# A change to a kernel

A Trainium2 kernel in raw Bass. Each change is traced through the code before it is run; then its result is given, and at the end why.

## The inputs

From the reference program:

~~~python
D_MODEL = 1024
BATCH = 1
SEQ = 1024
DEPTH = 1
D_MIX = D_MODEL
SB_HEADS = 8
SB_HEAD_DIM = 64
SB_WIDTH = SB_HEADS * SB_HEAD_DIM
GLA_HEADS = 4
GLA_DK = 64
GLA_DV = 128
GLA_KW = GLA_HEADS * GLA_DK
GLA_VW = GLA_HEADS * GLA_DV
GLA_GATE_RANK = 16
GLA_GATE_TAU = 16.0
GLA_CHUNK = 64
Q_BLOCK = 128
D_IN = 3 * SB_WIDTH + 2 * GLA_KW + 2 * GLA_VW + GLA_GATE_RANK
N_GROUPS = 4
EXPERTS_PER_GROUP = 8
N_EXPERTS = N_GROUPS * EXPERTS_PER_GROUP
TOP_K = 2
D_FF_EXPERT = 512
MOE_BLOCK = 128
RMS_EPS = 1e-6
kernel_name = "hymba_stickbreak_gla_hiermoe"
_drawn_inputs = setup_inputs
def setup_inputs(seed: int = 0) -> dict:
    key = jax.random.key(seed)
    ks = jax.random.split(key, 16)
    f32 = jnp.float32
    nrm = lambda k, shape, s: jax.random.normal(k, shape, f32) * s
    return {
        "x": nrm(ks[0], (BATCH, SEQ, D_MODEL), 1.0),
        "ln1_g": 1.0 + nrm(ks[1], (DEPTH, D_MODEL), 0.02),
        "w_in": nrm(ks[2], (DEPTH, D_MODEL, D_IN), D_MODEL ** -0.5),
        "gla_gate_w2": nrm(ks[3], (DEPTH, GLA_GATE_RANK, GLA_KW), GLA_GATE_RANK ** -0.5),
        "gla_gate_b": nrm(ks[4], (DEPTH, GLA_KW), 0.1),
        "gla_norm_g": 1.0 + nrm(ks[5], (DEPTH, GLA_VW), 0.02),
        "w_out": nrm(ks[6], (DEPTH, D_MIX, D_MODEL), D_MIX ** -0.5),
        "ln2_g": 1.0 + nrm(ks[7], (DEPTH, D_MODEL), 0.02),
        "w_group": nrm(ks[8], (DEPTH, D_MODEL, N_GROUPS), D_MODEL ** -0.5),
        "b_group": nrm(ks[9], (DEPTH, N_GROUPS), 0.01),
        "w_expert": nrm(ks[10], (DEPTH, D_MODEL, N_EXPERTS), D_MODEL ** -0.5),
        "b_expert": nrm(ks[11], (DEPTH, N_EXPERTS), 0.01),
        "exp_w_gate": nrm(ks[12], (DEPTH, N_EXPERTS, D_MODEL, D_FF_EXPERT), D_MODEL ** -0.5),
        "exp_w_up": nrm(ks[13], (DEPTH, N_EXPERTS, D_MODEL, D_FF_EXPERT), D_MODEL ** -0.5),
        "exp_w_down": nrm(ks[14], (DEPTH, N_EXPERTS, D_FF_EXPERT, D_MODEL), D_FF_EXPERT ** -0.5),
        "ln_f_g": 1.0 + nrm(ks[15], (D_MODEL,), 0.02),
    }
def setup_inputs(seed=0):
    import zlib
    import numpy as np
    out = dict(_drawn_inputs(seed))
    spreads = {}
    factors = {'gla_norm_g': 3.27, 'b_group': 17.548, 'b_expert': 11.849, 'ln_f_g': 8.171, 'ln2_g': 3.125}
    for name, (base, spread) in spreads.items():
        noise = np.random.default_rng([zlib.crc32(name.encode()), seed]).standard_normal(out[name].shape)
        drawn = base * np.exp(spread * noise) if base else spread * noise
        out[name] = __import__('jax').numpy.asarray(drawn.astype(out[name].dtype))
    for name, factor in factors.items():
        out[name] = (out[name] * factor).astype(out[name].dtype)
    return out
~~~

## The kernel

This version passes the check below. Parts that the changes do not touch are left out, as marked.

~~~python
from contextlib import ExitStack
import numpy as np
import concourse.bass as bass
from concourse import mybir
F32 = mybir.dt.float32
F32R = mybir.dt.float32r
I32 = mybir.dt.int32
U32 = mybir.dt.uint32
ALU = mybir.AluOpType
ACT = mybir.ActivationFunctionType
X = mybir.AxisListType.X
P = 128
T = 1024
D = 1024
NT = T // P
KD = D // P
HALF = 512
NH = T // HALF
SB_HEADS, SB_DIM = 8, 64
SB_PAIRS = SB_HEADS // 2
SB_W = SB_HEADS * SB_DIM
GLA_HEADS, DK, DV = 4, 64, 128
# ... lines 23 to 37 left out
LEVELS = 7
GROUPS, PER_GROUP = 4, 8
EXPERTS = GROUPS * PER_GROUP
LOGITS = GROUPS + EXPERTS
FF = 512
KF = FF // P
CAP = 96
# ... lines 45 to 47 left out
SCALE = SB_DIM ** -0.5
INVALID = 4096
STRIDE = CAP * -(-T // CAP)
# ... lines 51 to 54 left out
        self.eng, self.sem, self.at, self.n = eng, sem, 0, 0
# ... lines 56 to 65 left out
        self.at, self.n = base + i * per, 0
# ... lines 67 to 69 left out
        self.at, self.n = base + per * times, 0
# ... lines 71 to 73 left out
def _build(nc, ctx, a):
    def sb(name, shape, dt=F32, c=ctx):
        return c.enter_context(nc.sbuf_tensor(name, shape, dt))
    front_sems, passing = [], [True]
    def sem(name, c=None):
        handle = nc.alloc_semaphore(name=name)
        if passing[0]:
            front_sems.append(handle)
        return handle
# ... lines 83 to 86 left out
    ps = ctx.enter_context(nc.psum_tensor("ps", [P, 8, HALF], F32))
# ... lines 88 to 93 left out
    eps_t = sb("eps_t", [P, 1])
# ... lines 95 to 102 left out
    k = dict(nc=nc, sb=sb, sem=sem, ps=ps, a=a, ident=ident, ones=ones, eps_t=eps_t, V=V, G=G, A=A,
             h2_dram=h2_dram, y2_dram=y2_dram, x1_dram=x1_dram, slots=slots)
    with nc.Block() as block:
        @block.gpsimd
        def _(pool):
# ... lines 108 to 111 left out
            pool.memset(eps_t[:], EPS).then_inc(made, 1)
            pool.wait_ge(made, 3)
    with ExitStack() as c0:
        cat = sb("cat", [P, KD, T], F32, c0)
        raw = sb("w_raw", [P, 2, KD, FF], F32, c0)
        high, lower = (sb(n, [P, 2, KD, FF], F32R, c0) for n in ("w_high", "w_lower"))
        wo_in = [nc.alloc_semaphore(name=f"wo_in{n}") for n in range(KD)]
        wohi, wolo = (nc.alloc_semaphore(name=n) for n in ("o_wohi", "o_wolo"))
        wo = [[x[:, kd // 4, 2 * (kd % 4):2 * (kd % 4) + 2, :].rearrange("p a n -> p (a n)") for kd in range(KD)]
              for x in (raw, high, lower)]
        wo += [wo_in, wohi, wolo]
        h_hi, h_lo = (x[:].rearrange("p a k n -> p (a k n)").rearrange("p (k n) -> p k n", k=KD) for x in (high, lower))
        in_parts = [sb(f"in_{n}", [P, 2, KD, P], F32R, c0) for n in ("hi", "lo")]
        pieces = raw[:].rearrange("p a k n -> p (a k n)").rearrange("p (j n) -> p j n", n=T)
        with ExitStack() as front:
            w = dict(raw=pieces[:, 0:3].rearrange("p j (k n) -> p j k n", n=P), v=pieces[:, 3],
                     sb_v=pieces[:, 6].rearrange("p (t n) -> p t n", n=P), sb_wT=pieces[:, 7],
                     q=pieces[:, 4:8:2], k=pieces[:, 5:8:2])
            w["in"] = [sem(f"sbw_in{j}") for j in range(3)]
# ... lines 131 to 137 stand in the diff
                stick_breaking(k, c2, h_hi, h_lo, cat, w)
            router = (sb("wr", [P, KD, LOGITS], F32, c0), sb("rb", [P, LOGITS], F32, c0), sb("g2c", [P, KD], F32, c0),
                      nc.alloc_semaphore(name="router_in"))
            with ExitStack() as c2:
                linear_attention(k, c2, h_hi, h_lo, cat, w, wo, router)
        passing[0] = False
        gf, gf_in = sb("gf", [P, D], F32, c0), sem("c_gf")
        yb = high[:].rearrange("p a k n -> p (a k n)").rearrange("p (j n) -> p j n", n=T).bitcast(F32)
        x1 = [cat[:, t] for t in range(4)] + [pieces[:, t] for t in range(4)]
        ya = [pieces[:, t] for t in range(4, NT)] + [cat[:, t] for t in range(4, NT)]
        with ExitStack() as c:
            tiles = expert_tiles(k, c, cat, raw, high, lower)
            with ExitStack() as c2:
                tables = mix_and_route(k, c2, c, cat, in_parts, tiles, wo, router, retire)
            experts(k, c, tables, tiles, in_parts, gf, gf_in, x1, ya, yb)
def bank(k, i, n=HALF, p=P):
    return k["ps"][0:p, i, 0:n]
def norm_and_turn(k, c, h_hi, h_lo, xn, w):
    nc, sb, sem, a, ident, ones, V, A = (k[n] for n in ("nc", "sb", "sem", "a", "ident", "ones", "V", "A"))
    w_raw, w_first, w_hi, w_lo, whi_done, wlo_done, projd = (w[n] for n in ("raw", "first", "hi", "lo", "hi_done", "lo_done", "projd"))
# ... lines 158 to 160 left out
    ss = sb("ss", [P, NT], F32, c)
    rms = sb("rms", [P, NT], F32, c)
    inv = sb("inv", [P, NT], F32, c)
    g1 = sb("g1", [P, KD], F32, c)
    x_in = [sem(f"x_in{t}", c) for t in range(NT)]
    g_in = sem("g_in", c)
    rms_done, xn_done = sem("rms_done", c), sem("xn_done", c)
# ... lines 168 to 171 left out
    with nc.Block() as block:
# ... lines 173 to 186 left out
        def _(act):
            A.step(act.activation(spare[:], ones[:, 0:1], ACT.Sqrt))
            for t in range(NT):
                act.wait_ge(x_in[t], 16)
                A.step(act.activation(squares[:], xt[:, t, :], ACT.Square, accum_out=ss[:, t:t + 1]))
                if t % per == per - 1:
                    part = slice(t + 1 - per, t + 1)
# ... lines 194 to 198 left out
            for n, (hf, kd) in enumerate(groups):
                act.wait_ge(turned, n + 1)
                act.activation(h_hi[:, kd, hf * HALF:(hf + 1) * HALF], bank(k, n % 4), ACT.Copy,
                               scale=g1[:, kd:kd + 1]).then_inc(hi_done, 1)
        @block.vector
        def _(dve):
            def normalize(hf):
                part = slice(hf * per, (hf + 1) * per)
# ... lines 207 to 227 left out
        def _(pe):
# ... lines 229 to 238 left out
            def project_q(first, last):
                for x in range(first, last):
# ... lines 241 to 243 left out
                    w_, h = ((w_hi, h_hi), (w_hi, h_lo), (w_lo, h_hi))[x % 3]
# ... lines 245 to 257 left out
    for kd in range(KD):
# ... lines 259 to 262 left out
def stick_breaking(k, c, h_hi, h_lo, cat, w):
    nc, sb, sem, ps, a, ident = (k[n] for n in ("nc", "sb", "sem", "ps", "a", "ident"))
    w_raw, w_hi, w_lo, w_in_s, hi_done, lo_done, projd = (w[n] for n in ("raw", "hi", "lo", "in", "hi_done", "lo_done", "projd"))
# ... lines 266 to 275 left out
     pv_done, cat_done, one, mask_made, blank_w2) = (sem(n, c) for n in names)
# ... lines 277 to 279 left out
    STEPS = SB_PAIRS * NT
# ... lines 281 to 286 left out
    z_before = [sum(len(chunks(x)) for x in range(g)) for g in range(STEPS + 1)]
# ... lines 288 to 306 left out
    with nc.Block() as block:
# ... lines 308 to 327 left out
        def _(act):
# ... lines 329 to 337 left out
            def evict(n):
# ... lines 339 to 343 left out
                scale = DK ** -0.5 if p == SB_PAIRS and j == 0 else 1.0
# ... lines 345 to 356 left out
            def scan_sigmoids(g):
# ... lines 358 to 360 left out
                for n, (s, e) in enumerate(chunks(g)):
                    c = z_before[g] + n
                    act.wait_ge(z_done, c + 1)
                    act.activation(stay[:, b, :, s:e], ps[:, 2 * (c % 2):2 * (c % 2) + 2, 0:e - s], ACT.Sigmoid,
                                   scale=-SCALE).then_inc(stay_done, 1)
            def weight_sigmoids(g, first=0, last=2):
# ... lines 367 to 369 left out
                for n, (s, e) in tuple(enumerate(chunks(g)))[first:last]:
                    c = z_before[g] + n
                    act.activation(beta[:, b, :, s:e], ps[:, 2 * (c % 2):2 * (c % 2) + 2, 0:e - s], ACT.Sigmoid,
                                   scale=SCALE).then_inc(beta_done, 1)
# ... lines 374 to 477 left out
        def _(pe):
# ... lines 479 to 495 left out
            def z(g):
                p, i = g // NT, block_of(g)
                for n, (s, e) in enumerate(chunks(g)):
# ... lines 499 to 503 left out
                    for m, (q_, k_) in enumerate(((q_hi, k_hi), (q_hi, k_lo), (q_lo, k_hi))):
                        for h in range(2):
                            rows = slice(SB_DIM * h, SB_DIM * (h + 1))
# ... lines 507 to 536 left out
            def values(g):
                p, i = g // NT, block_of(g)
                pe.wait_ge(copied, turns[g] + len(parts(g)))
                if g >= 1:
                    pe.wait_ge(cat_done, g)
# ... lines 542 to 550 left out
            pe.wait_ge(qkv_done, 5)
            pe.wait_ge(lows_done, 4)
            for g in range(STEPS + 1):
                p, n = divmod(g, NT)
                front, between, back = (part and (6 * (p + 1) + group_at[n], *part)
                                        for part in (fill[n] if p < SB_PAIRS else (None,) * 3))
                if g < STEPS:
# ... lines 558 to 561 left out
                    turn_w(g - 1, between)
                if back:
                    project_part(*back)
                if g >= 1:
# ... lines 566 to 571 stand in the diff
    w_raw, w_hi, w_lo, w_in_s, hi_done, lo_done, projd = (w[n] for n in ("raw", "hi", "lo", "in", "hi_done", "lo_done", "projd"))
    q_f, k_f, low = w["q"], w["k"], w["v"]
    wo_raw, wo_hi, wo_lo, wo_in, wohi, wolo = wo
    b_all = sb("b_all", [P, 2, T], F32, c)
    vT = sb("vT", [P, 2, T], F32, c)
    v = sb("gv", [P, NT, 2 * DV], F32, c)
# ... lines 578 to 580 left out
    s_all = sb("s_all", [P, 2, NT, P], F32, c)
    k_dec = sb("k_dec", [P, NT, P], F32, c)
    e_last = sb("e_last", [P, NT], F32, c)
    masks = sb("masks", [P, LEVELS, P // 2], F32, c)
# ... lines 585 to 594 stand in the diff
    V0, R0, Q1, K1, V1, R1 = first, first + 2, first + 4, first + 5, first + 6, first + 8
    LAST = first + 10
    def half_bank(n):
        return 4 + n % 4 if n < 4 else 4 + n % 2 if n < 8 or n in (14, 15) else n % 2
# ... lines 599 to 611 left out
    with nc.Block() as block:
# ... lines 613 to 674 left out
        def _(act):
# ... lines 676 to 701 left out
            def decays_1():
# ... lines 703 to 705 left out
                act.activation(vT[:, 1], vT[:, 1], ACT.Exp, scale=1.0 / TAU).then_inc(dec_e, 1)
                act.wait_ge(state_done, NT - 1)
                act.activation(e_last[:], b_all[:, 1, P - 1:T:P], ACT.Exp, scale=1.0 / TAU).then_inc(dec_e, 1)
            def powers(g):
                act.wait_ge(dif, 2 * g + 2)
                act.activation(e[:, g % 2], e[:, g % 2], ACT.Exp, scale=1.0 / TAU).then_inc(exp_done, 1)
            def sigmoids_1():
                act.wait_ge(cat_done, 2)
                act.wait_ge(out_done, 20)
                act.wait_ge(dif, 2 * STEPS)
                for h in range(2):
                    act.activation(b_all[:, h], gate_place(1, h), ACT.Sigmoid).then_inc(sig_done, 1)
            def squares(p, h):
                act.wait_ge(o_ready, p + 1)
                if h:
                    act.wait_ge(gated, 2 * p + 1)
                if p:
                    act.wait_ge(ql_done, STEPS)
                    act.wait_ge(kl_done, STEPS)
                o = ps[:, 2 * h:2 * h + 2, :].rearrange("p b n -> p (b n)")
                act.activation(e[:, h] if p else norm_place(0, h), o, ACT.Square).then_inc(sq_done, 1)
            def logs(p, h):
                act.wait_ge(summed, 2 * p + h + 1)
                s = sum_banks(p, h).rearrange("p b n -> p (b n)")
                act.activation(norm_place(p, h), s, ACT.Ln, bias=k["eps_t"][:], scale=1.0 / DV).then_inc(ln_done, 1)
            def roots(p, h):
                act.wait_ge(ln_done, 2 + 2 * p + h)
# ... lines 733 to 738 stand in the diff
            act.wait_ge(x_done, 4)
            A.step(act.activation(e[:], b_all[:], ACT.Abs))
            A.step(act.activation(e[:], e[:], ACT.Exp, scale=-1.0))
            act.activation(e[:], e[:], ACT.Ln, bias=1.0).then_inc(ln_done, 1)
# ... lines 743 to 793 left out
            for kd in range(SB_PAIRS):
                split_wo(kd)
            for t in range(2):
                act.activation(w_hi[:, t, 0:SB_PAIRS], cat[:, 0:SB_PAIRS, t * P:(t + 1) * P], ACT.Copy).then_inc(cathi, 1)
            sigmoids_1()
            for kd in range(SB_PAIRS, KD - 1):
                split_wo(kd)
            table_of(ACT.Ln)
# ... lines 802 to 811 stand in the diff
                dve.wait_ge(hi_done, t + 1)
                dve.tensor_tensor(w_lo[:, t % 2], w_raw[:, t % 3], w_hi[:, t % 2].bitcast(F32), ALU.subtract)\
                   .then_inc(lo_done, 1)
            def gate_0(n):
                t, hf = first + n // 2, n % 2
                place = gate_place(0, t - R0)[:, hf * HALF:(hf + 1) * HALF]
                dve.wait_ge(out_done, n + 1)
                dve.tensor_tensor(place, bank(k, half_bank(n)), place, ALU.mult).then_inc(r_done, 1)
# ... lines 820 to 822 left out
            def take_v(p, first, last):
                if p:
                    dve.wait_ge(o_ready, p)
                for n in range(first, last):
                    dve.wait_ge(vturn, 4 * p + n + 1)
                    dve.tensor_copy(v[:, 2 * n:2 * n + 2, :].rearrange("p t n -> p (t n)"),
                                    bank(k, 2 + n % 2 if p else n)).then_inc(v_done, 1)
            def exponents(g):
# ... lines 831 to 837 left out
                dve.tensor_tensor(el[:, :, 0, :], ref, bl[:, :, 0, :], ALU.subtract).then_inc(dif, 1)
                dve.tensor_tensor(el[:, :, 1, :], bl[:, :, 1, :], ref, ALU.subtract).then_inc(dif, 1)
# ... lines 840 to 892 left out
            def place_level(g):
# ... lines 894 to 896 left out
                dve.wait_ge(pred_done, 2 * g)
                dve.wait_ge(own_done, 4 if g < LEVELS + 2 else 6 if g == LEVELS + 2 else 8)
                if p:
                    dve.wait_ge(o_ready, p)
                for h in range(2):
# ... lines 902 to 905 left out
                    src = bank(k, 4 + 2 * (g % 2) + h).rearrange("p (q b n) -> p q b n", q=NT, n=n)
                    dve.copy_predicated(dst, msk, src).then_inc(pred_done, 1)
            def gate_out(p):
                dve.wait_ge(r_done, 4 + 2 * p)
                dve.wait_ge(o_ready, p + 1)
                for h in (1, 0):
# ... lines 912 to 914 left out
                    dve.scalar_tensor_tensor(gate_place(p, h), o, gn[:, 2 * p + h:2 * p + h + 1], gate_place(p, h),
                                             ALU.mult, ALU.mult).then_inc(gated, 1)
            def normed(p):
                dve.wait_ge(gated, 2 * p + 2)
# ... lines 919 to 924 stand in the diff
            for n in range(4):
                pr, hf = divmod(n, 2)
                dve.wait_ge(u_done, n + 1)
                dve.wait_ge(small, 48)
                dve.tensor_scalar(b_all[:, pr, hf * HALF:(hf + 1) * HALF], bank(k, n), gb[:, pr:pr + 1], None,
                                  ALU.add).then_inc(x_done, 1)
            dve.wait_ge(x_done, 4)
            dve.wait_ge(ln_done, 1)
            V.step(dve.scalar_tensor_tensor(e[:], b_all[:], 0.0, e[:], ALU.min, ALU.subtract))
            for pr in range(2):
                for t in range(NT):
                    x = e[:, pr, t * P:(t + 1) * P]
                    V.mark(dve.tensor_tensor_scan(b_all[:, pr, t * P:(t + 1) * P], x, x, 0.0, ALU.add, ALU.bypass))
                if pr == 0:
# ... lines 939 to 1012 left out
            for kd in range(1, SB_PAIRS):
                split_wo(kd)
            for t in range(2):
                dve.wait_ge(cathi, t + 1)
                dve.tensor_tensor(w_lo[:, t, 0:SB_PAIRS], cat[:, 0:SB_PAIRS, t * P:(t + 1) * P],
                                  w_hi[:, t, 0:SB_PAIRS].bitcast(F32), ALU.subtract).then_inc(catlo, 1)
            gate_1(0)
            gate_1(1)
# ... lines 1021 to 1027 stand in the diff
                t, hf = first + n // 2, n % 2
                if hf == 0:
                    pe.wait_ge(lo_done, t + 1)
                if n in (4, 5):
                    pe.wait_ge(out_done, n - 3)
                elif n in (6, 7):
                    pe.wait_ge(r_done, n - 5)
                elif n in (8, 9):
                    pe.wait_ge(own_done, n - 6)
                elif n in (14, 15):
                    pe.wait_ge(pred_done, 14)
                elif n in (16, 17):
                    pe.wait_ge(ln_done, 2)
                elif n >= 8:
                    pe.wait_ge(out_done, n - 1)
# ... lines 1043 to 1049 left out
            def turn_v(p, first, last):
                pe.wait_ge(out_done, (16 if last == 4 else 15) if p else 4)
                if p:
                    pe.wait_ge(ln_done, 3)
                else:
                    pe.wait_ge(x_done, 4)
# ... lines 1056 to 1064 left out
            def diagonal(p):
                pe.wait_ge(v_done, 4)
                for t in range(NT):
                    for h in range(2):
                        rows = slice(DK * h, DK * (h + 1))
# ... lines 1070 to 1072 left out
            def diagonal_of(p, h):
# ... lines 1074 to 1077 left out
                rows = slice(DK * h, DK * (h + 1))
# ... lines 1079 to 1093 left out
            def updates(p):
                pe.wait_ge(kdec_done, 2 * p + 2)
                for t in range(NT - 1):
                    for h in range(2):
                        rows = slice(DK * h, DK * (h + 1))
# ... lines 1099 to 1102 left out
            def level(g):
# ... lines 1104 to 1107 left out
                elif g == 1:
                    pe.wait_ge(state_done, NT - 1)
                else:
                    pe.wait_ge(pred_done, 2 * (g - 1))
                if g == LEVELS + 1:
                    pe.wait_ge(out_done, 16)
                for t in range(NT):
                    for h in range(2):
                        rows = slice(DK * h, DK * (h + 1))
# ... lines 1117 to 1130 stand in the diff
                for t in range(1, NT):
                    for h in range(2):
                        rows = slice(DK * h, DK * (h + 1))
# ... lines 1134 to 1139 stand in the diff
                src = e[:, h] if p else norm_place(0, h)
# ... lines 1141 to 1159 stand in the diff
            project(5)
            diagonal(0)
            turn_k(0)
            project(6)
            project(7)
            updates(0)
            level(0)
            for g in range(1, 6):
                project(7 + g)
# ... lines 1169 to 1175 stand in the diff
            project(15)
            turn_v(1, 0, 2)
            level(7)
            turn_v(1, 2, 4)
# ... lines 1180 to 1186 left out
            turn_k(1)
            level(10)
            updates(1)
            level(11)
# ... lines 1191 to 1201 stand in the diff
    for n, (x, name) in enumerate((("g", "gate"), ("u", "up"))):
        w[x] = (raw[:, n], a[f"exp_w_{name}"][0], [sem(f"e_{x}_in{m}") for m in range(2)])
        parts[x] = (high[:, n], lower[:, n], sem(f"e_{x}hi"), sem(f"e_{x}lo"))
    x_g = sb("x_g", [P, 2, D], F32, c)
# ... lines 1206 to 1208 left out
    w_d, d_in = [cat[:, KF * j:KF * (j + 1), :] for j in range(2)], [[sem(f"e_d_in{j}{m}") for m in range(2)] for j in range(2)]
    scattered, more_in = ([sem(f"e_{n}{j}") for j in range(2)] for n in ("scattered", "more"))
    nothing = sb("nothing", [1, 4], F32, c)
# ... lines 1212 to 1220 left out
def mix_and_route(k, c, out_c, cat, cat_parts, tiles, wo, router, retire):
    nc, sb, sem, ps, a, ident, ones, V, G = (k[n] for n in ("nc", "sb", "sem", "ps", "a", "ident", "ones", "V", "G"))
# ... lines 1223 to 1226 left out
    weights, parts, x, who, lists, who_made, gathered, (w_d, d_in, scattered, more_in, nothing) = tiles
    (w_g, wg_dram, g_in), (w_u, wu_dram, u_in) = weights["g"], weights["u"]
    (g_hi, g_lo, ghi, glo), (u_hi, u_lo, uhi, ulo) = parts["g"], parts["u"]
    wo_raw, wo_hi, wo_lo, wo_in, wohi, wolo = wo
    cat_hi, cat_lo = cat_parts
    sq = sb("sq", [P, D], mybir.dt.bfloat16, c)
# ... lines 1233 to 1237 left out
    ss, rms, inv = (sb(n, [P, 2], F32, c) for n in ("o_ss", "o_rms", "o_inv"))
# ... lines 1239 to 1242 left out
    rows = sb("rows", [P, NT, 2, 4], F32, c)
# ... lines 1244 to 1250 left out
    before = sb("before", [P, P], F32, c)
# ... lines 1252 to 1260 left out
        sb(n, [P, NT], F32, c) for n in ("gmax", "gsum", "smax", "smax2", "less", "e2", "den", "swapped"))
# ... lines 1262 to 1267 left out
    x_in = [sem(f"xr_in{j}") for j in range(2)]
    small, blanked, listed, lists_in, x1_out = (
        sem(f"o_{n}") for n in ("small", "blanked", "listed", "lists_in", "x1_out"))
# ... lines 1271 to 1274 left out
        sem(n) for n in names)
# ... lines 1276 to 1279 left out
    def mix_bank(t, hf):
        return hf + (2 * (t % 2) if t else 4)
    def x1(t):
        return cat[:, :, t * P:(t + 1) * P]
    def pieces(ap):
        return ap.rearrange("p (a n) -> p a n", n=P)
    with nc.Block(no_gpsimd_drain=True) as block:
        @block.sync
        def _(sp):
# ... lines 1289 to 1293 left out
            for n, (tile, dram_, landed) in enumerate((weights["g"], weights["u"])):
                sp.wait_ge(wolo, 4 * n + 4)
                for m in range(2):
                    part = slice(4 * m, 4 * m + 4)
# ... lines 1298 to 1308 left out
            for m in range(2):
                part = slice(KF // 2 * m, KF // 2 * (m + 1))
# ... lines 1311 to 1317 left out
        def _(pool):
# ... lines 1319 to 1348 left out
            pool.wait_ge(x1_done, NT)
# ... lines 1350 to 1358 left out
        def _(act):
            def powers(n):
# ... lines 1361 to 1364 left out
                if n == 1:
                    split(w_g, g_hi, g_in, ghi, 0)
                act.wait_ge(need_exp, 2 * n + 2)
                act.activation(e2[:, t0:t1], less[:, t0:t1], ACT.Exp).then_inc(expd, 1)
# ... lines 1369 to 1391 stand in the diff
                    act.wait_ge(ready, 1)
            act.wait_ge(mm_done, NT)
            powers(1)
            split(w_g, g_hi, g_in, ghi, 1)
            for m in range(2):
                split(w_u, u_hi, u_in, uhi, m)
        @block.vector
        def _(dve):
            tt, ts, red = dve.tensor_tensor, dve.tensor_scalar, dve.tensor_reduce
            def choose(n):
# ... lines 1402 to 1418 left out
                tt(t4_, gl, over(gmax_, S4), ALU.subtract).then_inc(need_exp, 1)
# ... lines 1420 to 1462 left out
            def take_turned(t):
                if t >= 1:
                    dve.wait_ge(lg, t)
                for m in range(2):
                    dve.wait_ge(turned, 2 * t + m + 1)
                    dve.tensor_copy(x1T[:, 4 * m:4 * m + 4, :].rearrange("p k n -> p (k n)"), bank(k, 4 + m)).then_inc(x1T_done, 1)
            def invert(t):
                dve.wait_ge(rms_done, t + 1)
# ... lines 1471 to 1473 left out
                dve.reciprocal(inv[:, t % 2:t % 2 + 1], rms[:, t % 2:t % 2 + 1]).then_inc(inv_done, 1)
                dve.wait_ge(inv_done, t + 1)
            def score(t):
                dve.wait_ge(lg, t + 1)
                dve.scalar_tensor_tensor(logits[:, t, :], bank(k, 6, LOGITS), inv[:, t % 2:t % 2 + 1], rb[:], ALU.mult,
                                         ALU.add).then_inc(logit_done, 1)
            def normalize(t):
                j = t % 2
                if t == 0:
                    dve.wait_ge(blanked, 16)
                    dve.wait_ge(small, 16)
                if t >= 2:
                    dve.wait_ge(h2_out[j], 16 * (t // 2))
                dve.scalar_tensor_tensor(h2[:, j].rearrange("p (k a q) -> p a q k", k=KD, a=KD),
# ... lines 1488 to 1516 stand in the diff
                    choose(0)
            take_turned(NT - 1)
            invert(NT - 1)
            normalize(NT - 1)
            score(NT - 1)
# ... lines 1522 to 1527 left out
            V.step(red(extra[:], over_cap, X, ALU.add))
            V.step(dve.tensor_tensor_scan(upto[:], extra[:], extra[:], 0.0, ALU.add, ALU.bypass))
# ... lines 1530 to 1555 left out
            for m in range(2):
                dve.wait_ge(ghi, m + 1)
                part = slice(4 * m, 4 * m + 4)
                dve.tensor_tensor(g_lo[:, part], w_g[:, part], g_hi[:, part].bitcast(F32), ALU.subtract).then_inc(glo, 1)
        @block.tensor
        def _(pe):
# ... lines 1562 to 1568 left out
            def turn(t):
                pe.wait_ge(x1_done, t + 1)
                if t >= 1:
                    pe.wait_ge(x1T_done, 2 * t)
                for m in range(2):
                    for q in range(4):
                        mm = pe.transpose(ps[:, 4 + m, q * P:(q + 1) * P], cat[:, 4 * m + q, t * P:(t + 1) * P], ident[:])
                    mm.then_inc(turned, 1)
            def score(t):
                pe.wait_ge(x1T_done, 2 * (t + 1))
                if t == 0:
                    pe.wait_ge(ready, 1)
                else:
                    pe.wait_ge(logit_done, t)
                for kd in range(KD):
                    mm = pe.matmul(bank(k, 6, LOGITS), x1T[:, kd, :], wr[:, kd, :], start=(kd == 0), stop=(kd == KD - 1))
# ... lines 1585 to 1600 stand in the diff
                            place(0)
                        for x_, w_ in ((cat_hi, wo_hi), (cat_lo, wo_hi), (cat_hi, wo_lo)):
                            mm = pe.matmul(bank(k, mix_bank(t, hf)), x_[:, j, kd, :], w_[kd][:, cols], start=(n == 0),
                                           stop=(n == 3 * KD - 1))
# ... lines 1605 to 1611 stand in the diff
            pe.wait_ge(logit_done, NT)
            pe.matmul(ps[:, 6, 0:EXPERTS], ones[:], run[:, NT, :], start=True, stop=True).then_inc(total_done, 1)
            pe.wait_ge(ext, 1)
            pe.matmul(ps[:, 5, 0:2 * P], ones[:], diag.rearrange("p a n -> p (a n)"), start=True, stop=True).then_inc(ext_mm, 1)
    return block_e, block_row, halves
def experts(k, c, tables, tiles, x_parts, gf, gf_in, x1, ya, yb):
    nc, sb, sem, ps, ident, G = (k[n] for n in ("nc", "sb", "sem", "ps", "ident", "G"))
    block_e, block_row, halves = tables
    weights, parts, x_g, who, lists, who_made, gathered, (w_d, d_in, scattered, more_in, nothing) = tiles
    (w_g, wg, g_in), (w_u, wu, u_in) = weights["g"], weights["u"]
    wd = k["a"]["exp_w_down"][0]
    HF = KF // 2
    d_hi, d_lo = (sb(n, [P, KF, D], F32R, c) for n in ("d_hi", "d_lo"))
# ... lines 1625 to 1632 left out
    x1_in, ya_in, yb_in = ([sem(f"c_{n}_in{t}") for t in range(NT)] for n in ("x1", "ya", "yb"))
    ss, rms, inv = (sb(n, [P, NT], F32, c) for n in ("c_ss", "c_rms", "c_inv"))
    spare = sb("c_spare", [P, 1], F32, c)
    sum1, added, summed, ssd, rmsd, invd, od, stored, table = (
        sem(f"c_{n}") for n in ("sum1", "added", "summed", "ss", "rms", "inv", "out", "stored", "table"))
# ... lines 1638 to 1656 left out
    def load(sp, tile, dram_, e, landed, m):
        part = slice(4 * m, 4 * m + 4)
        sp.dma_start(tile[:, part], dram_[bass.ds(e, 1)].rearrange("o (p k) n -> p (o k) n", p=P)[:, part])\
          .then_inc(landed[m], 16)
    with nc.Block(no_gpsimd_drain=True) as block:
        @block.sync
        def _(sp):
            def down(j, e, m):
                part = slice(HF * m, HF * (m + 1))
# ... lines 1666 to 1722 left out
        def _(pool):
# ... lines 1724 to 1729 left out
            def name_places(j, b):
                at = lists[0:CAP, bass.ds(b, 1), :]
# ... lines 1732 to 1739 left out
            with pool.Fori(0, n_less) as i:
                for j in range(2):
# ... lines 1742 to 1757 left out
                    at = pool.value_load(block_row[0:1, bass.ds(b + EXPERTS, 1)], min_val=0, max_val=STRIDE)
# ... lines 1759 to 1776 left out
        def _(act):
# ... lines 1778 to 1793 left out
            def d_split(b, j, loaded, m, first=False):
# ... lines 1795 to 1797 left out
                part = slice(HF * m, HF * (m + 1))
# ... lines 1799 to 1802 left out
            def evict(b, j, i):
# ... lines 1804 to 1806 left out
                act.activation(y[j][0:CAP, :], ps[0:CAP, 2:4, :].rearrange("p b n -> p (b n)"), ACT.Copy,
                               scale=weight[j][0:CAP, 0:1]).then_inc(y_done, 1)
# ... lines 1809 to 1856 left out
        def _(dve):
            def g_split(b, m):
                dve.wait_ge(ghi, 2 * b + m + 1)
                part = slice(4 * m, 4 * m + 4)
# ... lines 1861 to 2042 left out
~~~

## The check

Each version is built for the chip and then run in the instruction-level simulator with its race detector on. The run must end, and the outputs must be finite and agree with the reference within bounds. A version can fail by a data race, a semaphore race, a deadlock, NaN or inf, wrong values, a read of memory that it has not written, or a refusal by the build. The simulator fills memory that was never written with NaN and refuses most reads of bytes that still belong to an earlier tile.

## Change 1, to the kernel above

~~~diff
--- before.py
+++ after.py
@@ -131,7 +131,7 @@
             w.update((n, sem(f"sb_{n}")) for n in ("hi_done", "lo_done", "projd"))
             w.update(zip(("hi", "lo"), in_parts), first=[sem(f"sbw_first{j}") for j in range(3)])
             w.update(w2=sb("w2", [P, KW], F32, c0), gb=sb("gb", [P, GLA_PAIRS], F32, c0),
-                     gn=sb("gn", [P, GLA_HEADS], F32, c0), small=sem("g_small"))
+                     gn=sb("gn", [P, GLA_HEADS], F32, c0), small=sem("g_small"), u_done=sem("g_u"))
             with ExitStack() as c2:
                 norm_and_turn(k, c2, h_hi, h_lo, cat, w)
             with ExitStack() as c2:
@@ -566,6 +566,14 @@
                     values(g - 1)
                 if g < STEPS and n == 0:
                     turn_v(p)
+            pe.wait_ge(qkv_done, 30)
+            pe.wait_ge(stay_done, z_before[STEPS])
+            pe.wait_ge(beta_done, z_before[STEPS])
+            pe.wait_ge(w["small"], 48)
+            for n in range(4):
+                pr, hf = divmod(n, 2)
+                pe.matmul(bank(k, n), w["w2"][:, pr * P:(pr + 1) * P], w["v"][:, hf * HALF:(hf + 1) * HALF],
+                          start=True, stop=True).then_inc(w["u_done"], 1)
 def linear_attention(k, c, h_hi, h_lo, cat, w, wo, router):
     nc, sb, sem, ps, a, ident, ones, V, A, G = (
         k[n] for n in ("nc", "sb", "sem", "ps", "a", "ident", "ones", "V", "A", "G"))
@@ -585,10 +593,11 @@
     w2, gb, gn, small = (w[n] for n in ("w2", "gb", "gn", "small"))
     spare = sb("spare", [P, 1], F32, c)
     names = "g_made g_out g_rdone g_vturn g_v g_decay g_dec_e g_dec g_kturn g_kdec g_dif g_exp g_ql g_kl g_diag g_own " \
-            "g_lev g_pred g_upd g_state g_o g_sq g_sig g_sum g_rms g_cat g_u g_x g_ln g_gated g_cathi g_catlo".split()
+            "g_lev g_pred g_upd g_state g_o g_sq g_sig g_sum g_rms g_cat g_x g_ln g_gated g_cathi g_catlo".split()
     (made, out_done, r_done, vturn, v_done, decay, dec_e, dec, kturn, kdec_done, dif, exp_done, ql_done, kl_done,
      diag_done, own_done, lev_done, pred_done, upd, state_done, o_ready, sq_done, sig_done, summed, rms_done, cat_done,
-     u_done, x_done, ln_done, gated, cathi, catlo) = (sem(n) for n in names)
+     x_done, ln_done, gated, cathi, catlo) = (sem(n) for n in names)
+    u_done = w["u_done"]
     w_dram = a["w_in"][0].rearrange("(k p) c -> p k c", p=P)
     STEPS = GLA_PAIRS * LEVELS
     first = GLA_FIRST
@@ -733,6 +742,8 @@
                 act.activation(norm_place(p, h), norm_place(p, h), ACT.Exp, scale=-0.5).then_inc(rms_done, 1)
             def table_of(function):
                 A.step(act.activation(spare[:], ones[:, 0:1], function))
+            def first_cat_hi(part):
+                act.activation(w_hi[:, 0, part], cat[:, part, 0:P], ACT.Copy).then_inc(cathi, 1)
             def split_wo(kd):
                 act.wait_ge(wo_in[kd], 16)
                 act.activation(wo_hi[kd], wo_raw[kd], ACT.Copy).then_inc(wohi, 1)
@@ -802,10 +813,14 @@
             squares(1, 0)
             squares(1, 1)
             split_wo(KD - 1)
+            first_cat_hi(slice(SB_PAIRS, SB_PAIRS + 2))
             logs(1, 0)
             logs(1, 1)
             roots(1, 0)
             roots(1, 1)
+            table_of(ACT.Sqrt)
+            act.wait_ge(cat_done, 4)
+            first_cat_hi(slice(SB_PAIRS + 2, KD))
         @block.vector
         def _(dve):
             def split_lo(t):
@@ -919,6 +934,10 @@
                 for h in range(2):
                     dve.wait_ge(rms_done, 2 * p + h + 1)
                     dve.tensor_tensor(gate_place(p, h), gate_place(p, h), norm_place(p, h), ALU.mult).then_inc(cat_done, 1)
+            def first_cat_lo(part, n):
+                dve.wait_ge(cathi, n)
+                dve.tensor_tensor(w_lo[:, 0, part], cat[:, part, 0:P], w_hi[:, 0, part].bitcast(F32),
+                                  ALU.subtract).then_inc(catlo, 1)
             def split_wo(kd):
                 dve.wait_ge(wohi, kd + 1)
                 dve.tensor_tensor(wo_lo[kd], wo_raw[kd], wo_hi[kd].bitcast(F32), ALU.subtract).then_inc(wolo, 1)
@@ -1021,7 +1040,9 @@
             gate_out(1)
             for kd in range(SB_PAIRS, KD):
                 split_wo(kd)
+            first_cat_lo(slice(SB_PAIRS, SB_PAIRS + 2), 3)
             normed(1)
+            first_cat_lo(slice(SB_PAIRS + 2, KD), 4)
         @block.tensor
         def _(pe):
             def project(n):
@@ -1117,14 +1138,14 @@
                         mm = pe.matmul(ps[:, 4 + 2 * (g % 2) + h, t * (P // 2):(t + 1) * (P // 2)],
                                        kl[rows, g % 2, t * P:(t + 1) * P], ql[rows, g % 2, t, :], start=True, stop=True)
                 mm.then_inc(lev_done, 1)
-            def outputs(p):
-                pe.wait_ge(pred_done, 2 * LEVELS * (p + 1))
-                pe.wait_ge(own_done, 4 * (p + 1))
-                pe.wait_ge(state_done, (NT - 1) * (p + 1))
-                pe.wait_ge(dec, 2 * p + 2)
+            def outputs_0():
+                pe.wait_ge(pred_done, 2 * LEVELS)
+                pe.wait_ge(own_done, 4)
+                pe.wait_ge(state_done, NT - 1)
+                pe.wait_ge(dec, 2)
                 for h in (1, 0):
                     if h == 0:
-                        pe.wait_ge(out_done, 20 if p else 14)
+                        pe.wait_ge(out_done, 14)
                     for t in range(NT):
                         pe.matmul(ps[:, 2 * h + t // 4, (t % 4) * P:(t % 4 + 1) * P], v[:, t, h * DV:(h + 1) * DV],
                                   s_all[:, h, t, :], start=(t % 4 == 0), stop=False)
@@ -1134,6 +1155,22 @@
                         mm = pe.matmul(ps[:, 2 * h + t // 4, (t % 4) * P:(t % 4 + 1) * P], k_dec[rows, t - 1, :],
                                        vT[rows, 0, t * P:(t + 1) * P], start=False, stop=(t % 4 == 3))
                 mm.then_inc(o_ready, 1)
+            def outputs_1():
+                pe.wait_ge(state_done, 2 * (NT - 1))
+                pe.wait_ge(own_done, 8)
+                pe.wait_ge(dec, 4)
+                pe.wait_ge(out_done, 20)
+                for t in range(1, NT):
+                    for h in range(2):
+                        rows = slice(DK * h, DK * (h + 1))
+                        pe.matmul(ps[:, 2 * h + t // 4, (t % 4) * P:(t % 4 + 1) * P], k_dec[rows, t - 1, :],
+                                  vT[rows, 0, t * P:(t + 1) * P], start=(t in (1, 4)), stop=False)
+                pe.wait_ge(pred_done, 2 * STEPS)
+                for h in (1, 0):
+                    for t in range(NT):
+                        mm = pe.matmul(ps[:, 2 * h + t // 4, (t % 4) * P:(t % 4 + 1) * P], v[:, t, h * DV:(h + 1) * DV],
+                                       s_all[:, h, t, :], start=False, stop=(t % 4 == 3))
+                mm.then_inc(o_ready, 1)
             def sums(p, h):
                 pe.wait_ge(gated, 2 * p + 2)
                 pe.wait_ge(sq_done, 2 * p + h + 1)
@@ -1141,19 +1178,11 @@
                 for hf in range(2):
                     mm = pe.matmul(sum_banks(p, h)[:, hf, :], ones[:], src[:, hf * HALF:(hf + 1) * HALF], start=True, stop=True)
                 mm.then_inc(summed, 1)
-            def mix_first_half(t, at):
-                pe.wait_ge(catlo, t + 1)
-                pe.wait_ge(wolo, SB_PAIRS)
-                for hf in range(2):
-                    for kd in range(SB_PAIRS):
-                        for m, (x_, w_) in enumerate(((w_hi, wo_hi), (w_lo, wo_hi), (w_hi, wo_lo))):
-                            pe.matmul(bank(k, at + hf), x_[:, t, kd, :], w_[kd][:, hf * HALF:(hf + 1) * HALF],
-                                      start=(kd == 0 and m == 0), stop=False)
-            pe.wait_ge(small, 48)
-            for n in range(4):
-                pr, hf = divmod(n, 2)
-                pe.matmul(bank(k, n), w2[:, pr * P:(pr + 1) * P], low[:, hf * HALF:(hf + 1) * HALF],
-                          start=True, stop=True).then_inc(u_done, 1)
+            def mix_part(t, at, hf, kds):
+                for m, (x_, w_) in enumerate(((w_hi, wo_hi), (w_lo, wo_hi), (w_hi, wo_lo))):
+                    for kd in kds:
+                        pe.matmul(bank(k, at + hf), x_[:, t, kd, :], w_[kd][:, hf * HALF:(hf + 1) * HALF],
+                                  start=(kd == 0 and m == 0), stop=False)
             for n in range(5):
                 project(n)
             turn_v(0, 0, 4)
@@ -1169,7 +1198,7 @@
                 level(g)
             level(6)
             project(13)
-            outputs(0)
+            outputs_0()
             project(14)
             for h in range(2):
                 sums(0, h)
@@ -1191,11 +1220,22 @@
             project(19)
             level(12)
             level(13)
-            outputs(1)
-            mix_first_half(0, 4)
+            outputs_1()
+            sb_part, first_pair = range(SB_PAIRS), range(SB_PAIRS, SB_PAIRS + 2)
+            pe.wait_ge(catlo, 1)
+            pe.wait_ge(wolo, SB_PAIRS)
+            for hf in range(2):
+                mix_part(0, 4, hf, sb_part)
+            pe.wait_ge(catlo, 2)
+            mix_part(1, 2, 0, sb_part[0:1])
             for h in range(2):
                 sums(1, h)
-            mix_first_half(1, 2)
+            mix_part(1, 2, 0, sb_part[1:])
+            mix_part(1, 2, 1, sb_part)
+            pe.wait_ge(catlo, 3)
+            pe.wait_ge(wolo, SB_PAIRS + 2)
+            for hf in range(2):
+                mix_part(0, 4, hf, first_pair)
 def expert_tiles(k, c, cat, raw, high, lower):
     sb, sem, a = k["sb"], k["sem"], k["a"]
     w, parts = {}, {}
@@ -1369,23 +1409,25 @@
             def split(tile, hi, landed, done, m):
                 act.wait_ge(landed[m], 16)
                 act.activation(hi[:, 4 * m:4 * m + 4], tile[:, 4 * m:4 * m + 4], ACT.Copy).then_inc(done, 1)
-            for t in range(-1, NT):
-                if t + 1 < NT:
-                    if t >= 1:
-                        act.wait_ge(mm_done, t)
-                    part = slice(SB_PAIRS if t < 1 else 0, KD)
-                    act.activation(cat_hi[:, (t + 1) % 2, part], cat[:, part, (t + 1) * P:(t + 2) * P], ACT.Copy).then_inc(cathi, 1)
-                if t >= 0:
-                    j = t % 2
-                    act.wait_ge(x1_done, t + 1)
-                    if t >= 1:
-                        act.wait_ge(ss_done, t)
-                    act.activation(pieces(sq[:]), x1(t), ACT.Square, accum_out=ss[:, j:j + 1]).then_inc(ss_done, 1)
-                    act.wait_ge(ss_done, t + 1)
-                    if t >= 2:
-                        act.wait_ge(inv_done, t - 1)
-                    act.activation(rms[:, j:j + 1], ss[:, j:j + 1], ACT.Sqrt, bias=k["eps_t"][:],
-                                   scale=1.0 / D).then_inc(rms_done, 1)
+            def cat_split(t):
+                if t >= 2:
+                    act.wait_ge(mm_done, t - 1)
+                part = slice(SB_PAIRS if t == 1 else 0, KD)
+                act.activation(cat_hi[:, t % 2, part], cat[:, part, t * P:(t + 1) * P], ACT.Copy).then_inc(cathi, 1)
+            cat_split(1)
+            for t in range(NT):
+                if t + 2 < NT:
+                    cat_split(t + 2)
+                j = t % 2
+                act.wait_ge(x1_done, t + 1)
+                if t >= 1:
+                    act.wait_ge(ss_done, t)
+                act.activation(pieces(sq[:]), x1(t), ACT.Square, accum_out=ss[:, j:j + 1]).then_inc(ss_done, 1)
+                act.wait_ge(ss_done, t + 1)
+                if t >= 2:
+                    act.wait_ge(inv_done, t - 1)
+                act.activation(rms[:, j:j + 1], ss[:, j:j + 1], ACT.Sqrt, bias=k["eps_t"][:],
+                               scale=1.0 / D).then_inc(rms_done, 1)
                 if t == batches[0][1]:
                     powers(0)
                     act.activation(e2[:, NT - 1:NT], ones[:, 0:1], ACT.Sqrt).then_inc(ready, 1)
@@ -1488,29 +1530,35 @@
                                          x1(t).rearrange("p a (q k) -> p a q k", k=KD), inv[:, j:j + 1],
                                          g2[:].rearrange("p (a q k) -> p a q k", a=KD, k=KD),
                                          ALU.mult, ALU.mult).then_inc(h2_done, 1)
+            def cat_split(t):
+                dve.wait_ge(cathi, t)
+                part = slice(SB_PAIRS if t == 1 else 0, KD)
+                dve.tensor_tensor(cat_lo[:, t % 2, part], cat[:, part, t * P:(t + 1) * P],
+                                  cat_hi[:, t % 2, part].bitcast(F32), ALU.subtract).then_inc(catlo, 1)
+            def add_x(t):
+                j = t % 2
+                dve.wait_ge(x_in[j], 16 * (t // 2) + 16)
+                dve.wait_ge(mm_done, t + 1)
+                dve.tensor_tensor(x1(t), ps[:, mix_bank(t, 0):mix_bank(t, 0) + 2, :].rearrange("p b (a n) -> p (b a) n", n=P),
+                                  pieces(x[:, j]), ALU.add).then_inc(x1_done, 1)
+            cat_split(1)
             V.step(dve.memset(run[:, 0, :], 0.0))
-            for t in range(-1, NT):
-                j = t % 2
-                if t + 1 < NT:
-                    dve.wait_ge(cathi, t + 2)
-                    part = slice(SB_PAIRS if t < 1 else 0, KD)
-                    dve.tensor_tensor(cat_lo[:, 1 - j, part], cat[:, part, (t + 1) * P:(t + 2) * P],
-                                      cat_hi[:, 1 - j, part].bitcast(F32), ALU.subtract).then_inc(catlo, 1)
-                if t >= 1:
-                    take_turned(t - 1)
-                if t >= 0:
-                    dve.wait_ge(x_in[j], 16 * (t // 2) + 16)
-                    dve.wait_ge(mm_done, t + 1)
-                    dve.tensor_tensor(x1(t), ps[:, mix_bank(t, 0):mix_bank(t, 0) + 2, :].rearrange("p b (a n) -> p (b a) n", n=P),
-                                      pieces(x[:, j]), ALU.add).then_inc(x1_done, 1)
-                if t >= 1:
+            for t in range(NT):
+                add_x(t)
+                if t >= 2:
                     score(t - 1)
+                if t + 2 < NT:
+                    cat_split(t + 2)
                 if t == 0:
                     dve.wait_ge(router_in, 80)
                     dve.tensor_tensor(wr[:], wr[:], over(g2c[:], [P, KD, LOGITS]), ALU.mult).then_inc(ready, 1)
-                if 0 <= t < NT - 1:
+                if t < NT - 1:
                     invert(t)
                     normalize(t)
+                if t == 1:
+                    score(0)
+                if t < NT - 1:
+                    take_turned(t)
                 if t == batches[0][1]:
                     dve.wait_ge(made, MADE)
                     dve.wait_ge(logit_done, t)
@@ -1585,16 +1633,19 @@
                 mm.then_inc(lg, 1)
             for t in range(NT + 1):
                 j = t % 2
-                if t < NT:
-                    pe.wait_ge(catlo, t + 1)
+                if 1 <= t < NT:
+                    pe.wait_ge(catlo, t)
                     if t >= 2:
                         pe.wait_ge(x1_done, t - 1)
                 for hf in range(2):
+                    if hf == 1 and t == 2:
+                        score(0)
                     if hf == 1 and t >= 1:
                         turn(t - 1)
-                    n = 0 if t > 1 else 3 * SB_PAIRS
+                    first_kd = (SB_PAIRS + 2, SB_PAIRS)[t] if t < 2 else 0
+                    n = 3 * first_kd
                     cols = slice(hf * HALF, (hf + 1) * HALF)
-                    for kd in range(0 if t > 1 else SB_PAIRS, KD if t < NT else 0):
+                    for kd in range(first_kd, KD if t < NT else 0):
                         if hf == 0 and t == 0:
                             pe.wait_ge(wolo, kd + 1)
                         if hf == 1 and kd == KD // 2 and t == batches[0][1] + 1:
@@ -1605,7 +1656,7 @@
                             n += 1
                 if t < NT:
                     mm.then_inc(mm_done, 1)
-                if t >= 1:
+                if t >= 2:
                     score(t - 1)
             place(1)
             pe.wait_ge(am_done, 3)
~~~

### Trace

1. Hunks in order.
 - w gains `u_done=sem("g_u")`.
 - stick_breaking's tensor stream gains four matmuls into banks 0 to 3, from w2 and `w["v"]`.
 - linear_attention drops g_u from its names and takes `w["u_done"]`.
 - ACT gains `first_cat_hi` on w_hi[:, 0, 4:6] and [6:8], a Sqrt table step and a wait on cat_done 4.
 - DVE gains `first_cat_lo` on w_lo, with cathi 3 and 4, and increments catlo.
 - `outputs` splits into `outputs_0` and `outputs_1`; the latter runs the state product first, in banks 0 to 3.
 - `mix_first_half` becomes `mix_part`; the u matmuls leave this block. The tail order becomes banks 4 and 5, one piece into bank 2, the two sums, the rest of bank 2 and bank 3, then the first pair into 4 and 5.
 - mix_and_route: `cat_split(1)` starts the loops on ACT and DVE; score and turn move; the PE starts t=0 at kd 6.

2. The u matmuls, new place. Do banks 0 to 3 still have readers? z writes banks `2 * (c % 2)` and the next one, so 0 to 3, and its readers are the two sigmoids. The waits `stay_done, z_before[STEPS]` and `beta_done, z_before[STEPS]` cover every chunk. The operand `w["v"]` is `low` in the next function; its groups belong to p = 4. Groups run 6 * (p + 1) for p = 0..3 plus the first 6, so 30 in all, which agrees with `qkv_done, 30`. Where that semaphore is incremented is left out. `small` at 48 stands for w2, gb and gn; its DMAs are left out too, though `blank_w2` is a stick_breaking name. The DVE reader waits `u_done, n + 1` on the same handle, and the first projections go to banks 4 to 7. Nothing printed breaks this place.

3. `outputs_1`, the written bits. First trip t = 1: `start=(t in (1, 4))` is true, bank 2h, columns 128 to 255. The Trainium skill's PSUM page says such a matmul clears the bits of the whole 2 KiB bank on the quadrants written. t = 2 and 3 find clear bits and overwrite. t = 4 starts bank 2h + 1, and 5 to 7 overwrite their columns. In the second loop t = 0 has start False: columns 0 to 127 of bank 2h are clear, so it overwrites; the other t add onto set bits. The sums are right. h = 0 and h = 1 use row halves 0-63 and 64-127 but different banks, so row tiles do not meet in a bank.

4. `outputs_1`, order. The moved `pred_done, 2 * STEPS` is 28. Before it only banks 0 to 3 are written, whereas level blocks are in `4 + 2 * (g % 2) + h`, banks 4 to 7. out_done 20 covers banks 0 and 1 of the last projections; s_all is read after the wait on 28. state_done 14, own_done 8 and dec 4 guard k_dec, s_all's diagonal and vT. The bank lines of diagonal_of and updates are left out. No fault is shown.

5. The o of pair 1 stays in PSUM: h = 0 in banks 0 and 1, h = 1 in banks 2 and 3. Its readers are `squares(1, h)` on ACT, with `o = ps[:, 2 * h:2 * h + 2, :]`, and `gate_out(1)` on DVE, h = 1 first. Both begin at o_ready 2, and squares(1, 1) waits for gated 3 as well. So bank 2 may be reused only after gated 3 and sq_done 4.

6. The tail on the PE queue after `outputs_1()`: wait catlo 1, wait wolo 4, `mix_part(0, 4, hf, sb_part)` for hf 0 and 1 (24 matmuls into banks 4 and 5, whose predicated copies are finished at pred_done 28), wait catlo 2, then `mix_part(1, 2, 0, sb_part[0:1])`. With at = 2 and hf = 0 that writes `bank(k, 2)`, columns 0 to 511. Its first matmul has kd = 0 and m = 0, so start is true and it overwrites.

7. Does anything make that write follow the readers of bank 2? In the old text `mix_first_half(1, 2)` stood behind both `sums(1, h)`, whose lines `pe.wait_ge(gated, 2 * p + 2)` and `pe.wait_ge(sq_done, 2 * p + h + 1)` give gated 4 and sq_done 3, then 4. The new piece stands in front of both. The other candidate is catlo 2. DVE raises it in `for t in range(2)`, whose program text is followed by `gate_1(0)`, `gate_1(1)` and only then `gate_out(1)`. So catlo 2 is reached before DVE even issues the read of bank 2. wolo 4 comes from split_wo(0..3), earlier still. Counts 3 and 4 of catlo come from `first_cat_lo`, after gate_out, but the PE asks for 2 only.

8. Could queue order close it? The PE's matmuls run in order among themselves, which says nothing of ACT or DVE. o_ready 2 releases the readers, and the PE goes on with 24 matmuls that take no notice of them. On ACT squares(1, 0) comes first, then squares(1, 1) after gated 3, so the latter's read of bank 2 comes late and can fall beside or behind the overwrite. mix_part holds no wait. The suspicion does not close: two accesses to bank 2 lie unordered, and the skill's PSUM page also calls a TensorE write beside another engine's access of one bank and quadrant a collision.

9. The first-tile copies, briefly. w_hi[:, 0, 4:6] was projection weight; `first_cat_hi` follows sigmoids_1, which waits out_done 20, so no projection still reads it. cat[:, 4:6] is final by the cat_done 2 wait there. DVE waits cathi 3, after that, and then 4. ACT waits cat_done 4, which normed(1) gives after rms_done 4; roots precede the wait, so there is no cycle.

10. mix_and_route. cat_split on ACT increments cathi for t = 1..7, DVE waits `cathi, t`, and the PE waits `catlo, t`. t = 2 writes slot 0 after mm_done 1; t = 7 slot 1 after mm_done 6. For t = 0, n starts at 18 with kd = 6, continuing banks 4 and 5 without a start; t = 1 starts n at 12 with kd = 4 in banks 2 and 3. score(0) is issued at t = 2, hf = 1, ahead of turn(1), and DVE takes turn 0 before that. These agree.

11. Weighing. Values would be damaged too if the overwrite came first, but that hangs on timing, while the missing order holds on every schedule. The race detector should stop at PE's write to bank 2 against squares(1, 1) or gate_out(1). The forecast is a data race on PSUM.

Verdict before the run: it fails with a data race (chance of passing: 4 in 100).

### Result

The version failed with a data race.

~~~text
PsumBankConflict: PSUM bank conflict (core 0): DVE READ(ps) and the earlier PE WRITE(ps) both use PSUM bank 2, partitions 0-31, and nothing orders them: the earlier instruction is PE instruction #2651 and engine DVE is only synchronized with PE instructions through #2624.
Prior Instruction I-5036 :  PE Matmult out=[dt.float32@ps_set+1024:[[4096, 128], [1, 512]]] in=[dt.float32r@w_lower_set:[[8192, 128], [1, 512]], dt.float32r@in_hi_set+1024:[[2048, 128], [1, 128]]] start_tensor_calc=False stop_tensor_calc=False tile_size=(128, 128) tile_position=(0, 0) 
Current Instruction I-4009 : DVE TensorScalarPtr wait:S[g_o]>=2 out=[dt.float32@cat_set+7168:[[8192, 128], [1, 1024]]] in=[dt.float32@ps_set+1024:[[4096, 128], [1, 1024]], dt.float32@gn_set+3:[[4, 128], [1, 1]], dt.float32@cat_set+7168:[[8192, 128], [1, 1024]]] op0=AluOpType.mult reverse0=False op1=AluOpType.mult reverse1=False apply_transpose=False is_tensor_scalar_addr=False is_scalar_tensor_tensor=True is_tensor_tensor_scan=False negate_second_output=False  update:S[g_gated]++1
~~~

## Trying a fix

Steps 5 to 8 found this. PE #2651, 27 matmuls after #2624, is the third of `mix_part(1, 2, 0, sb_part[0:1])`; I-4009 is `gate_out(1)` at h = 1, reading bank 2. The early piece lacks gated 3 and sq_done 4; waits there keep its place.

~~~diff
--- before.py
+++ after.py
@@ -1228,4 +1228,6 @@
                 mix_part(0, 4, hf, sb_part)
             pe.wait_ge(catlo, 2)
+            pe.wait_ge(gated, 3)
+            pe.wait_ge(sq_done, 4)
             mix_part(1, 2, 0, sb_part[0:1])
             for h in range(2):
~~~

DVE takes h = 1 first, so gated 3 ends its read of bank 2; sq_done 4 ends that of `squares(1, 1)`. Both depend on o_ready 2 and earlier work, not on the delayed matmuls, so no cycle appears. Bank 3 is written after `sums(1, 1)`, behind the same counts. No storage is added. The remaining risk is a second fault in the later hunks of mix_and_route, whose counts agree where printed. Chance of passing: 90 in 100.

The patched version passed the check.

The pass confirms that the piece in bank 2 lacked order after the reads of pair 1's output; the version was not run on a chip. It cures the fault, the piece kept before the sums. `sq_done, 4` implies gated 3, as `squares(1, 1)` waits for it. Given up: `sums(1, 0)`, which asked for sq_done 3, now follows sq_done 4. Each wait alone is untested.

## Why change 1 failed

Two engines' accesses to one PSUM bank and quadrant must be ordered, reads of a finished result included; the check and the Trainium skill's PSUM page both ask it. Before the change, the waits inside `sums(1, h)` protected these lines from in front. On a chip, that page says, an overlap raises PSUM_COLLISION with wrong reads, and an early overwrite would destroy the output.

The trace in hindsight. The forecast was right. Steps 7 and 8 decided it, and they hold. The message confirms the DVE pair; the pair with ACT's `squares(1, 1)`, also named in step 11, was not reported, though the printed lines left it just as unordered. Steps 2 and 4 rested partly on left-out lines (where qkv_done rises, the bank lines of updates). The patched version's pass settles for the simulator the doubts on the u matmuls, the order of `outputs_1` and the reordered mixing loops, which it keeps.

To carry over. When matmuls into a reused PSUM bank are moved ahead of a helper, list the waits inside that helper and check that the waits left in front cover each other engine's last access, read or write, to the bank.
